# A change to a kernel

A Trainium2 kernel in Tile. Each change is traced through the code before it is run; then its result is given, and at the end why.

## The inputs

From the reference program:

~~~python
D_MODEL = 1024
BATCH = 1
SEQ = 512
DEPTH = 1
D_RNN = D_MODEL // 2
N_RNN_BLOCKS = 8
RNN_BLOCK = D_RNN // N_RNN_BLOCKS
CONV_WIDTH = 4
CONV_LEFT = 2
LRU_C = 8.0
N_ATTN_HEADS = 8
HEAD_DIM = 64
D_ATTN = N_ATTN_HEADS * HEAD_DIM
DILATED_PATTERNS = ((128, 1), (512, 4), (2048, 16))
Q_BLOCK = 128
N_BUCKETS = 32
MAX_DISTANCE = 1024
D_MIX = D_RNN + D_ATTN
D_IN = 2 * D_RNN + 3 * D_ATTN
D_FF = 4 * D_MODEL
EPS = 1e-6
NEG_INF = -1e30
kernel_name = "hybrid_rglru_dilated_attn_block"
_drawn_inputs = setup_inputs
def setup_inputs(seed: int = 0) -> dict:
    key = jax.random.key(seed)
    ks = jax.random.split(key, 24)
    f32 = jnp.float32
    def nrm(k, shape, s):
        return jax.random.normal(k, shape, f32) * s
    def gain(k, shape):
        return 1.0 + 0.02 * jax.random.normal(k, shape, f32)
    def lam(k):
        u = jax.random.uniform(k, (DEPTH, D_RNN), f32, minval=0.9, maxval=0.999)
        s = u ** (1.0 / LRU_C)
        return jnp.log(s) - jnp.log1p(-s)
    return {
        "x": jax.random.normal(ks[0], (BATCH, SEQ, D_MODEL), f32),
        "attn_norm_g": gain(ks[1], (DEPTH, D_MODEL)),
        "w_in": nrm(ks[2], (DEPTH, D_MODEL, D_IN), D_MODEL ** -0.5),
        "conv_w": nrm(ks[3], (DEPTH, CONV_WIDTH, D_RNN), CONV_WIDTH ** -0.5),
        "conv_b": nrm(ks[4], (DEPTH, D_RNN), 0.01),
        "lru_wa_fwd": nrm(ks[5], (DEPTH, N_RNN_BLOCKS, RNN_BLOCK, RNN_BLOCK), RNN_BLOCK ** -0.5),
        "lru_ba_fwd": nrm(ks[6], (DEPTH, D_RNN), 0.01),
        "lru_wx_fwd": nrm(ks[7], (DEPTH, N_RNN_BLOCKS, RNN_BLOCK, RNN_BLOCK), RNN_BLOCK ** -0.5),
        "lru_bx_fwd": nrm(ks[8], (DEPTH, D_RNN), 0.01),
        "lru_lam_fwd": lam(ks[9]),
        "lru_wa_bwd": nrm(ks[10], (DEPTH, N_RNN_BLOCKS, RNN_BLOCK, RNN_BLOCK), RNN_BLOCK ** -0.5),
        "lru_ba_bwd": nrm(ks[11], (DEPTH, D_RNN), 0.01),
        "lru_wx_bwd": nrm(ks[12], (DEPTH, N_RNN_BLOCKS, RNN_BLOCK, RNN_BLOCK), RNN_BLOCK ** -0.5),
        "lru_bx_bwd": nrm(ks[13], (DEPTH, D_RNN), 0.01),
        "lru_lam_bwd": lam(ks[14]),
        "rel_bias": nrm(ks[15], (N_BUCKETS, N_ATTN_HEADS), 0.5),
        "norm_rnn_g": gain(ks[16], (DEPTH, D_RNN)),
        "norm_attn_g": gain(ks[17], (DEPTH, D_ATTN)),
        "w_out": nrm(ks[18], (DEPTH, D_MIX, D_MODEL), D_MIX ** -0.5),
        "mlp_norm_g": gain(ks[19], (DEPTH, D_MODEL)),
        "w_up": nrm(ks[20], (DEPTH, D_MODEL, D_FF), D_MODEL ** -0.5),
        "w_down": nrm(ks[21], (DEPTH, D_FF, D_MODEL), D_FF ** -0.5),
        "final_norm_g": gain(ks[22], (D_MODEL,)),
    }
def setup_inputs(seed=0):
    import zlib
    import numpy as np
    out = dict(_drawn_inputs(seed))
    spreads = {}
    factors = {'lru_ba_fwd': 41.056,
     'lru_bx_fwd': 31.713,
     'lru_ba_bwd': 41.651,
     'lru_bx_bwd': 30.773,
     'norm_rnn_g': 74.933,
     'norm_attn_g': 79.315,
     'mlp_norm_g': 14.172,
     'final_norm_g': 22.615}
    for name, (base, spread) in spreads.items():
        noise = np.random.default_rng([zlib.crc32(name.encode()), seed]).standard_normal(out[name].shape)
        drawn = base * np.exp(spread * noise) if base else spread * noise
        out[name] = __import__('jax').numpy.asarray(drawn.astype(out[name].dtype))
    for name, factor in factors.items():
        out[name] = (out[name] * factor).astype(out[name].dtype)
    return out
~~~

## The kernel

This version passes the check below. Parts that the changes do not touch are left out, as marked.

~~~python
import math
from collections import deque
from contextlib import ExitStack
import numpy as np
import concourse.bass as bass
import concourse.tile as tile
from concourse import mybir
from concourse._compat import with_exitstack
from concourse.masks import make_identity
FT = mybir.dt.float32
FR = mybir.dt.float32r
AF = mybir.ActivationFunctionType
OP = mybir.AluOpType
P = 128
S = 512
D = 1024
# ... lines 17 to 50 left out
OSEQ = ("11", "s2", "s3", "s4", "21", "s1", "22")
# ... lines 52 to 60 left out
        half = window // (2 * dil)
        m += (rel % dil == 0) & (np.abs(rel) <= half * dil)
    nb = NBUCK // 2
    me = nb // 2
    n = np.abs(rel)
    nf = np.maximum(n, 1).astype(np.float32)
    large = me + (np.log(nf / np.float32(me)) / np.float32(math.log(MAXD / me))
                  * np.float32(nb - me)).astype(np.int32)
    large = np.minimum(large, nb - 1)
    bucket = np.where(rel > 0, nb, 0) + np.where(n < me, n, large)
    idx = (rel & 1) * S + (rel >> 1) + TH - 1
    keep = (m > 0) & (rel > 1 - S)
    pos = np.zeros((2 * S,), np.int64)
    pos[idx[keep]] = bucket[keep]
    logm = np.full((2 * S,), NEG, np.float32)
    logm[idx[keep]] = np.log(m[keep].astype(np.float64)).astype(np.float32)
    return np.concatenate([rel_bias[pos].T.reshape(P, NBC), np.tile(logm, NH).reshape(P, NBC)], axis=1)
@with_exitstack
def hybrid_kernel(ctx: ExitStack, tc, xw0, xw, xn, w_in, w_v, w_out, w_up, w_dn, gates, vecs, bias, fg, out):
    nc = tc.nc
    consts = ctx.enter_context(tc.tile_pool(name="consts", bufs=1))
    big = ctx.enter_context(tc.tile_pool(name="big", bufs=1))
    stream = ctx.enter_context(tc.tile_pool(name="stream", bufs=3))
    work = ctx.enter_context(tc.tile_pool(name="work", bufs=1))
    dram = ctx.enter_context(tc.tile_pool(name="dram", bufs=1, space=bass.MemoryType.DRAM))
    psum = ctx.enter_context(tc.tile_pool(name="psum", bufs=1, space=bass.MemoryType.PSUM))
    ctx.enter_context(tc.manual_schedule(engines={nc.tensor.engine, nc.scalar.engine, nc.vector.engine, nc.gpsimd.engine}))
    act = nc.scalar.activation
    stt = nc.vector.scalar_tensor_tensor
    NG = 25
    def g_(name, dt=FT, shape=(P, S)):
        return work.tile(list(shape), dt, name=name, tag="g", bufs=NG)
    def box(name, dt=FT):
        return work.tile([P, 8, S], dt, name=name, tag="g8", bufs=2)
    def twin(name):
        return work.tile([P, 2, S], FT, name=name, tag="g2", bufs=2)
    def small(name, w):
        return work.tile([P, w], FT, name=name, tag="sm%d" % w, bufs=8)
    def ps_(name, tag):
        return psum.tile([P, S], FT, name=name, tag=tag, bufs={"pj": 4, "gs": 2, "et": 2}[tag])
    def f(t):
        return t.bitcast(FT)
    vt = consts.tile([P, NVEC], FT, name="vt")
    def vec(n, i):
        return vt[:, VEC[n] + i:VEC[n] + i + 1]
    epsb = consts.tile([P, 1], FT, name="epsb")
    nc.vector.memset(epsb, EPS)
    ident = consts.tile([P, P], FT, name="ident")
    make_identity(nc, ident)
    mhalf = consts.tile([P, 4], FT, name="mhalf")
    nc.gpsimd.memset(mhalf, -0.5)
    warm = consts.tile([P, 1], FT, name="warm")
    act(warm, epsb, AF.Exp)
    pwarm = ps_("pwarm", "et")
    one = nc.const_aps.tensor(1.0, [P, P], FT)
    for _ in range(8):
        nc.tensor.matmul(pwarm[:, :P], lhsT=one, rhs=one, start=True, stop=True)
    def softplus_consts():
        ts, tt = nc.gpsimd.tensor_scalar, nc.gpsimd.tensor_tensor
        lam = vt[:, VEC["lam"]:VEC["lam"] + 8]
        e8, sp, z, z2, pl = [small(n, 8) for n in ("e8", "sp8", "z8", "z28", "pl8")]
        cneg = consts.tile([P, 8], FT, name="cneg")
# ... lines 123 to 130 left out
        tt(z, z, e8, op=OP.mult)
        tt(z2, z, z, op=OP.mult)
# ... lines 133 to 138 left out
        tt(pl, pl, z, op=OP.mult)
        ts(pl, pl, 2.0, None, op0=OP.mult)
        tt(sp, pl, sp, op=OP.add)
# ... lines 142 to 147 left out
    chunks.append(w_in[3])
    for ct in range(4, 8):
        chunks.append(w_in[ct])
    for kp in range(4):
        chunks.append(w_v[kp])
    for p in range(4):
        chunks.append(w_in[8 + p])
        chunks.append(w_in[12 + p])
    for n in range(2):
        for q in range(2):
            chunks.append(w_out[0, n, q])
    for n in OSEQ:
        chunks.append(("o", n))
    cu, cq, cd_ = {}, {}, []
    for h in range(2):
        for kind, f0 in up_steps(h):
            if kind == "n":
                cu[h, f0] = len(chunks)
                chunks.append(w_up[h * HF + f0])
            else:
                cq[h, f0, kind] = len(chunks)
                chunks.append((h, kind, f0, "u"))
        cd_.append(len(chunks))
        for a, b in (("11", "s1"), ("s2", "22"), ("s3", "21")):
# ... lines 172 to 176 left out
    st = {"rc": 0}
    def ublock(h, b, f):
        return w_up[h * HF + f + {"11": 0, "12": 1, "21": 2, "22": 3}[b]]
    def source(c):
        if not isinstance(c, tuple):
# ... lines 182 to 189 left out
    plain = deque(i for i, c in enumerate(chunks) if c is not None and not (isinstance(c, tuple) and (c[1][0] in "st" or c[0] == "o" and c[1] != "11")))
    def emit_dma():
        if plain:
            i = plain.popleft()
            r = stream.tile([P, 1024], FT, name="wraw", tag="wraw", bufs=3)
            nc.sync.dma_start(r, source(chunks[i]))
            raws[i] = r
    held, swap = {}, {}
# ... lines 198 to 201 left out
    def conv_hi(i):
        if i < len(chunks):
            i = swap.get(i, i)
            hi = stream.tile([P, 1024], FR, name="whi", tag="whi", bufs=4)
# ... lines 206 to 211 left out
    def remake(i):
        remade[i] = [g_("wlo", FR) for _ in range(2)]
# ... lines 214 to 217 left out
    def conv_lo(i):
        if i < len(chunks):
# ... lines 220 to 224 left out
            lo = stream.tile([P, 1024], FR, name="wlo", tag="wlo", bufs=4)
# ... lines 226 to 228 left out
            if isinstance(c, tuple) and c[0] == "o":
                return
            if isinstance(c, tuple) and len(c) == 4:
# ... lines 232 to 247 left out
            elif isinstance(c, tuple) and c[1][0] == "s":
                nxt = {"s1": ("s2", "22"), "s2": ("s4", "21")}.get(c[1])
                if nxt:
                    nc.gpsimd.dma_start(r, wblock(c[0], nxt[1], c[2]), accum_op=OP.add)
                    raws[cd_[c[0]] + {"s2": 2 * NQ + 2 * c[2], "s4": 6 * NQ + c[2]}[nxt[0]]] = r
# ... lines 253 to 264 left out
    def mm3(o, a, b, first, last, on=False):
# ... lines 266 to 272 left out
    h_hi = big.tile([P, KD, S], FR, name="h_hi", tag="bigA")
    h_lo = big.tile([P, KD, S], FR, name="h_lo", tag="bigB")
    XW, XG = S + 3 * P, S + KD
    ag = consts.tile([P, KD], FT, name="ag")
    xwt, w3, w3b = [], [], []
    for k in range(KD):
        if 4 <= k < 7:
            xwt.append(stream.tile([P, 1024], FT, name="wraw", tag="wraw", bufs=3)[:, :XW])
        else:
            xwt.append(work.tile([P, 1024], FT, name="tw", tag="tw", bufs=4)[:, :XW if k else XG + 3 * P])
# ... lines 283 to 293 left out
    def cvx(k):
        x, w = xwt[k][:, :S], xwt[k][:, S if k else XG:]
        g = ag[:, k:k + 1] if k else xwt[0][:, S:S + 1]
        if k == 0:
            w3b.extend([box("w3h", FR), box("w3l", FR)])
# ... lines 299 to 316 left out
        w3.append((hi, lo))
# ... lines 318 to 339 left out
    def wk(c, k):
        if c < 3 or (c, k) == (3, 0):
            return tuple(t[:, c * P:(c + 1) * P] for t in w3[k])
# ... lines 343 to 349 left out
        for tt in range(4):
            nc.tensor.transpose(pr[:, tt * P:(tt + 1) * P], cols(tt), ident)
        return pr
    def rstd_cols(ssc, n):
        v = small("rv", 4)
        nc.vector.tensor_scalar(v, ssc, 1.0 / n, EPS, op0=OP.mult, op1=OP.add)
        r = consts.tile([P, 4], FT, name="rcol_%d" % st["rc"])
        st["rc"] += 1
# ... lines 358 to 366 left out
        for tt in range(4):
# ... lines 368 to 386 left out
                for t in range(3):
                    nc.tensor.matmul(pxr[t], lhsT=wk(t, k)[a], rhs=hk(k)[b], start=i == 0 and k == 0, stop=False)
            if k == 0:
                mm3(pxr[3], wk(3, 0), hk(0), True, False)
            continue
        for t in range(3):
            mm3(pxr[t], wk(t, k), hk(k), False, k == KD - 1)
            if k == KD - 1 and t == 0:
                sqt = turned(sqx[0], "et")
    bt = consts.tile([P, 2 * NBC], FT, name="bt")
    nbd = dram.tile([NH, 2 * S], FT, name="nbd")
    def bias_prep():
        stt(bt[:, :NBC], bt[:, :NBC], -1.0, bt[:, NBC:], op0=OP.mult, op1=OP.subtract)
        nc.gpsimd.dma_start(bass.AP(tensor=nbd.tensor, offset=nbd.offset, ap=[[NBC, P], [1, NBC]]), bt[:, :NBC])
    tws = {}
    def load_tw(h, v):
        t = work.tile([P, 1024], FT, name="tw", tag="tw", bufs=4)[:, :2 * WN + TH + P]
        b = nbd.offset + h * 2 * S
        nc.sync.dma_start(t[:, WN:WN + TH + P], bass.AP(tensor=nbd.tensor, offset=b, ap=[[1, P], [1, TH + P]]))
        k = TH - WN - v
        nc.sync.dma_start(bass.AP(tensor=t.tensor, offset=t.offset, ap=[t.ap[0], [WN + TH + P, 2], [1, WN]]),
                          bass.AP(tensor=nbd.tensor, offset=b + S + k, ap=[[1, P], [P - 1 + v - k, 2], [1, WN]]))
        tws[h, v] = t
    def by_parity(t):
        return t.rearrange("p (s n) -> p s n", s=2)
    def in_turn(t):
        return t.rearrange("p (n s) -> p s n", s=2)
    halves = (slice(0, 64), slice(64, 128))
    xc, gt, gact = {}, {}, {}
    xrt = {}
    def conv_a(t, pp):
        xr = g_("xr")
        nc.vector.tensor_tensor(in_turn(xr), by_parity(pp), by_parity(rstd), op=OP.mult)
        if t == 0:
            xcb.append(box("xc"))
        c = xcb[0][:, t, :]
        act(c, xr, AF.Identity, scale=vec("w2", t), bias=vec("cb", t))
        xrt[t], xc[t] = xr, c
    def conv_b(t):
        xr, c = xrt.pop(t), xc[t]
        stt(c[:, 2:], xr[:, :S - 2], vec("w0", t), c[:, 2:], op0=OP.mult, op1=OP.add)
        stt(c[:, 1:], xr[:, :S - 1], vec("w1", t), c[:, 1:], op0=OP.mult, op1=OP.add)
        stt(c[:, :S - 1], xr[:, 1:], vec("w3", t), c[:, :S - 1], op0=OP.mult, op1=OP.add)
        xcs[t] = swapped(xcb[0][:, 4 + t, :], c)
    xcs, xcb = {}, []
    def swapped(o, t):
        for b in range(2):
            nc.sync.dma_start(o[halves[1 - b]], t[halves[b]])
        return o
    PG = ("gs", "et", "gs", "et", "pj", "pj", "pj", "gs", "et", "gs", "et", "pj", "pj", "pj", "pj", "gs")
    def lru_gates():
        tags = iter(PG)
        for t in range(4):
            for j in range(2):
                pg = [ps_("pg", next(tags)) for _ in range(2)]
                for d in range(2):
                    for b in range(2):
                        c = slice((2 * d + j) * DH, (2 * d + j + 1) * DH)
                        nc.tensor.matmul(pg[d][halves[b ^ d]], lhsT=gwr[t][halves[b], c], rhs=xc[t][halves[b]], start=True, stop=True)
                for d in range(2):
                    m = 2 * d + j
                    gact[t, m] = g_("ga")
                    act(gact[t, m], pg[d], AF.Sigmoid, bias=vec(("ba0", "bx0", "ba1", "bx1")[m], t))
    def lru_x(t):
        for m, x in ((1, xc[t]), (3, xcs.pop(t))):
            o = gact[t, m]
            nc.vector.tensor_tensor(o, o, x, op=OP.mult)
        del gwr[t], xc[t]
    lru_a, lab = {}, []
    def lru_exp(t):
        if not lab:
            lab.append(box("la"))
        for d in range(2):
            r = gact[t, 2 * d]
            a = lab[0][:, 2 * t + d, :]
            act(a, r, AF.Exp, scale=cneg[:, d * 4 + t:d * 4 + t + 1])
            act(r, r, AF.Tanh, scale=chalf[:, d * 4 + t:d * 4 + t + 1])
            lru_a[t, d] = a
    def lru_sqrt(t):
        for d in range(2):
            act(gact[t, 2 * d], gact[t, 2 * d], AF.Sqrt)
    def lru_gelu(t):
        act(gt[t], gt[t], AF.Gelu_apprx_tanh)
    def scan_ops(t):
        hs = []
        def one(d):
            def pre():
                r, ix, a = gact[t, 2 * d], gact.pop((t, 2 * d + 1)), lru_a[t, d]
                stt(r, a, 1.0, r, op0=OP.add, op1=OP.mult)
                nc.vector.tensor_tensor(ix, ix, r, op=OP.mult)
                hs.append(ix)
            def run():
                r, ix, a = gact.pop((t, 2 * d)), hs.pop(), lru_a.pop((t, d))
# ... lines 480 to 483 left out
                hs.append(r)
# ... lines 485 to 487 left out
        def pre1():
            keep = hs.pop()
            p1()
            hs.append(keep)
# ... lines 492 to 498 left out
    def scan_ops_end(t):
        def both():
            hs, g = scanned.pop(t), gt.pop(t)
# ... lines 502 to 508 left out
    def y_sq(y, half):
        t = g_("ysq")
        act(t, y, AF.Square)
        pend.setdefault(half, deque()).append(t)
# ... lines 513 to 518 left out
    def y_hi(k, y):
        ycat[k] = (g_("yh", FR), g_("yl", FR))
# ... lines 521 to 542 left out
    def gate_evac(t, p):
        g = g_("gt")
        nc.vector.tensor_tensor(g, p, rstd, op=OP.mult)
        gt[t] = g
# ... lines 547 to 624 left out
    for n, (k, tt) in enumerate(steps):
# ... lines 626 to 644 left out
    def s_hi(p, is_k):
        if is_k:
            pool, tag = (work, "kk") if p % 2 else (big, "bigD")
            kks[p] = pool.tile([P, 2, S + TH], FR, name="kk", tag=tag, bufs=1)
            t = kks[p][:, 0, :S]
        else:
            t = qs_[p, 0] = g_("qh", FR)
        act(t, raw[p, is_k], AF.Copy)
    def s_lo(p, is_k):
# ... lines 654 to 658 left out
        else:
            t = qs_[p, 1] = g_("ql", FR)
# ... lines 661 to 665 left out
    def att_s(p, us):
        for u in us:
            psq[p, u] = [ps_("ps", "pj" if u % 2 else "gs") for _ in range(2)]
        for i, (a, b) in enumerate(((0, 0), (0, 1), (1, 0))):
            for u in us:
                qt = QSEQ[u]
                w = {(0, 0): TH + TH - WN, (0, 1): 0, (1, 0): TH - WN, (1, 1): TH}[QT[qt]]
                for e, r in enumerate(halves):
                    nc.tensor.matmul(psq[p, u][e][:, :NK], lhsT=qs_[p, a][r, P * qt:P * qt + P], rhs=kks[p][r, b, w:w + NK], start=i == 0, stop=i == 2)
# ... lines 675 to 684 left out
            h = 2 * p + e
            t = ez[far][:, e, :] if p < 3 or u < 2 else g_("e")
            mn = small("mn", 1)
            x = t[:, :NK] if far else t[:, S - NK:]
            nc.vector.tensor_tensor_reduce(x, pss[e][:, :NK], tws[h, v][:, c0:c0 + NK], 1.0, 3.0e38, OP.add, OP.min, mn)
            act(x, x, AF.Exp, scale=-1.0, bias=mn, accum_out=zs[p][:, 4 * e + qt:4 * e + qt + 1])
            en[h][qt] = t
            if u in (1, 3):
                del tws[h, v]
        if u == 3:
            del qs_[p, 0], qs_[p, 1], kks[p]
    ez = [twin("e") for _ in range(2)]
    nc.gpsimd.memset(ez[0][:, :, :S - NK], 0.0)
    nc.gpsimd.memset(ez[1][:, :, NK:], 0.0)
    POS = (0, 2, 3, 1)
    turn, eb = {}, {}
    def at_(t, off, *dims):
        return bass.AP(tensor=t.tensor, offset=t.offset + off, ap=[list(t.ap[0])] + [list(d) for d in dims])
    def att_d(p, u):
        if u == 0:
            turn[p] = box("turn")
        qt = QSEQ[u]
        nc.vector.transpose(at_(turn[p], P // 4 * POS[qt], [P, 8], [1024, 4], [1, 32]), ez[QT[qt][1]])
    def att_m(p):
        t, b = turn.pop(p), box("ett")
        t, b = [x.rearrange("p (a c) n -> p a (c n)", c=2) for x in (t, b)]
        for i in range(4):
            for j in range(4):
                nc.sync.dma_start(b[32 * j:32 * j + 32, i, :], t[32 * i:32 * i + 32, j, :])
        eb[p] = b
    def blocks(jt):
        par, hj = jt // 2, jt % 2
        own = [(2 * (1 - par) + a, (P * hj if a else TH + P * hj)) for a in range(2)]
        oth = [(2 * par + a, (TH + P * hj if a else P * hj)) for a in range(2)]
        return (own + oth, slice(0, NK)) if hj else (oth + own, slice(S - NK, S))
    def att_t(h, jt):
        pt = ps_("pt", "et")
        bs = list(enumerate(blocks(jt)[0]))
        bs.pop(3 if jt % 2 else 0)
        for i, (qt, k) in bs:
            nc.tensor.transpose(pt[:, i * P:(i + 1) * P], en[h][qt][:, k:k + P], ident)
        if "t" not in et:
            et["t"] = box("ett")
        t = et[h, jt] = et["t"][:, 4 * (h % 2) + jt, :]
        c = slice(bs[0][0] * P, (bs[2][0] + 1) * P)
        act(t[:, c], pt[:, c], AF.Copy)
    def att_c(h, jt):
        hj = jt % 2
        qt = blocks(jt)[0][3 if hj else 0][0]
        c = slice(NK - 32, NK) if hj else slice(S - NK, S - NK + 32)
        nc.vector.transpose(et[h, jt][:, c], en[h][qt][:, c])
        if jt == 3:
            del en[h]
    def av_parts(jt):
        par, hj = jt // 2, jt % 2
        c = blocks(jt)[1]
        if par == hj:
            return [(c, c)]
        if hj:
            return [(slice(0, TH), slice(TH, S)), (slice(TH, NK), slice(0, WN))]
        return [(slice(TH, S), slice(0, TH)), (slice(S - NK, TH), slice(S - WN, S))]
    pav, zrow = {}, {}
    zd = dram.tile([4, 32, P], FT, name="zd")
    def att_z(p):
        rz, zt = [work.tile([P, 32], FT, name=n, tag="zt", bufs=3) for n in ("rz", "zt")]
        z = zs.pop(p)
        nc.vector.reciprocal(rz.rearrange("p (e r q) -> p e r q", e=2, r=4),
                             bass.AP(tensor=z.tensor, offset=z.offset, ap=[z.ap[0], [4, 2], [0, 4], [1, 4]]))
        nc.vector.transpose(zt, rz)
        nc.sync.dma_start(bass.AP(tensor=zd.tensor, offset=zd.offset + 32 * P * p, ap=[[32, 4], [P, 32], [1, 32]]), zt)
    def att_zd(p):
        zrow[p] = g_("zrow")
        for e in range(2):
            nc.sync.dma_start(zrow[p][halves[e]], bass.AP(tensor=zd.tensor, offset=zd.offset + 32 * P * p + 4 * S * e, ap=[[0, 16], [S, 4], [1, S]]))
    def att_y(p):
        y_add(1)
    at, osum, osp, yat = {}, {}, {}, {}
    tl, tr = slice(0, TH), slice(TH, S)
    def o_tiles(n):
        if n not in osp:
            osp[n] = (g_("oh", FR), g_("ol", FR))
        return osp[n]
    def o_src(n, k):
        return at[k][:, tl] if n == "11" else osum[n, k]
    def o_hi(n, k):
        act(o_tiles(n)[0][:, k * TH:(k + 1) * TH], o_src(n, k), AF.Copy)
    def o_lo(n, k):
        hi, lo = osp[n]
        c = slice(k * TH, (k + 1) * TH)
        nc.vector.tensor_tensor(lo[:, c], o_src(n, k), f(hi)[:, c], op=OP.subtract)
    def o_hi2(k):
        act(o_tiles(k)[0], at[2 + k], AF.Copy)
    def o_lo2(k):
        nc.vector.tensor_tensor(osp[k][1], at[2 + k], f(osp[k][0]), op=OP.subtract)
    osb = {}
    def o_sum(n, k):
        if n not in osb:
            osb[n] = g_("osum")
        o = osum[n, k] = osb[n][:, k * TH:(k + 1) * TH]
        a = at[k]
        if n == "s1":
            nc.vector.tensor_tensor(o, at[k + 2][:, tr], a[:, tr], op=OP.subtract)
        elif n == "s2":
            stt(o, a[:, tl], -1.0, osum["s1", k], op0=OP.mult, op1=OP.subtract)
        elif n == "s3":
            nc.vector.tensor_tensor(o, a[:, tl], a[:, tr], op=OP.subtract)
        else:
            stt(o, osum["s2", k], -1.0, at[k + 2][:, tl], op0=OP.mult, op1=OP.subtract)
    def o_part(w, tt, k):
        if w in ("21", "s4"):
            c = slice((w == "s4") * TH + tt * P, (w == "s4") * TH + (tt + 1) * P)
            return [t[:, c] for t in osp[k]]
        return [t[:, k * TH + tt * P:k * TH + (tt + 1) * P] for t in osp[w]]
    def ev_parts(p, e, jt):
        b, o = eb[p], pav[p][64 * e:64 * e + 64]
        h0 = 1 - jt % 2
        for n, qs in enumerate(((0, 3), (1, 2))):
# ... lines 802 to 805 left out
            else:
                a0 = 3 * h0
                yield at_(b, c + 1024 * a0, [1, 64]), at_(o, P * qs[0] + 32 * a0, [d, 2], [1, 32])
                k = 1 - qs.index(jt)
# ... lines 810 to 845 left out
        at[p] = g_("at")
        act(at[p], yat[p], AF.Copy, scale=vec("yg", 4 + p))
# ... lines 848 to 860 left out
    x1, x1n = {}, {}
    def wo_thunks():
# ... lines 863 to 885 left out
        st["wo"] = lambda tt: end(1, tt)
# ... lines 887 to 904 left out
    fillers.append(None)
# ... lines 906 to 910 left out
    def load_x():
        xb = big.tile([P, KD, S], FT, name="x1", tag="bigA")
        ws = big.tile([P, 4, 1024], FT, name="ws", tag="bigB")
        b12, b22, b21, s1 = [ws[:, i, :] for i in range(4)]
        tt = nc.vector.tensor_tensor
        def chunk(n, t):
            raws[C_WA + OSEQ.index(n)] = t
# ... lines 918 to 922 left out
        def sum1():
            tt(s1, b12, raws[C_WA], op=OP.add)
        def sum2():
            t = work.tile([P, 1024], FT, name="tw", tag="tw", bufs=4)
            tt(t, s1, b22, op=OP.add)
            chunk("s2", t)
            t4 = work.tile([P, 1024], FT, name="tw", tag="tw", bufs=4)
            chunk("s4", t4)
            more[1].append(lambda: tt(t4, t, b21, op=OP.add))
        def sum3():
            tt(b12, b12, b22, op=OP.add)
        for n, t in (("s3", b12), ("22", b22), ("21", b21), ("s1", s1)):
# ... lines 935 to 937 left out
        more.append([x_in(1, 0)])
        more.append([w_in(b22, "22")])
        more.append([sum1, x_in(2, 0), x_in(3, 0), w_in(b21, "21")])
        more.append([sum2, x_in(0, 1)])
        more.append([sum3, x_in(1, 1)])
        more.append([x_in(2, 1), x_in(3, 1)])
        more.append([emit_dma])
        more.append([emit_dma])
        more.append([emit_dma])
# ... lines 947 to 965 left out
            (1, 0, 2): [end(2)],
            (1, 1, 0): [sq_(2)], (1, 1, 2): [end(3)], (1, 1, 4): [add],
            (1, 3, 0): [sq_(3)], (1, 3, 2): [hi(0)], (1, 3, 3): [add, hi(1)], (2, 0, 2): [rnn_cols],
            (2, 0, 0): [lo(0), lo(1)], (2, 0, 4): [hi(2)],
            (2, 1, 2): [hi(3)], (2, 1, 4): [lo(2)], (2, 2, 3): [lo(3)]}
    for i in range(3):
        for key, (is_k, fn) in {(0, 2): (0, s_hi), (1, 0): (0, s_lo), (2, 2): (1, s_hi), (3, 0): (1, s_lo)}.items():
            plan.setdefault((i,) + key, []).append(lambda fn=fn, a=(i + 1, is_k): fn(*a))
    def beside(*key):
        for e in plan.pop(key, ()):
            e()
    for n in range(PRE):
        if n == 0:
            s_hi(0, 1)
            s_lo(0, 1)
        fill(1)
    assert not scans
    for key, fs in (((4, 1, 2), [(att_a, 2), (o_sum, "s1", 0), (o_sum, "s2", 0), (o_sum, "s3", 0), (o_sum, "s3", 1), (o_sum, "22", 0)]),
                    ((4, 2, 0), [(o_hi, "s2", 0), (o_hi, "11", 0)]), ((4, 2, 2), [(o_lo, "s2", 0), (o_lo, "11", 0)]),
                    ((4, 3, 0), [(att_q, 2), (o_hi, "11", 1), (o_hi, "s3", 0), (o_hi, "s3", 1)]), ((4, 3, 2), [(o_lo, "11", 1), (o_lo, "s3", 0)]),
                    ((4, 3, 4), [(att_y, 2), (o_lo, "s3", 1), (o_hi2, 0), (o_hi, "s1", 0), (o_hi, "22", 0)])):
        plan[key] = [op(*a) for a in fs]
    FILL = {(3, 0): (1, 1, 1, 0), (3, 1): (1, 1, 1, 0), (3, 2): (1, 1, 1, 0), (4, 0): (0, 1, 0, 0), (4, 1): (0, 1, 0, 1), (4, 2): (0, 1, 0, 0), (4, 3): (0, 1, 0, 0)}
    AVS = {(1, 2): (0,), (2, 2): (1,), (3, 2): (2,)}
    with tc.manual_schedule(engines={nc.sync.engine}):
        for i in range(5):
            for u in range(4):
                if i < 4:
                    for p in AVS.get((i, u), ()):
                        att_av(p, range(4))
                    if u % 2 == 0:
                        att_s(i, (u, u + 1))
                    if u == 2 and i < 3 or u == 0 and i:
                        for e in range(2):
                            load_tw(2 * (i + u // 2) + e, u // 2)
                if i == 4:
                    att_t(2 * i - 2, u)
                    att_t(2 * i - 1, u)
                if i < 4:
                    att_e(i, u)
                if i == 4:
                    att_c(2 * i - 2, u)
                    att_c(2 * i - 1, u)
                if u == 0 and i >= 1:
                    att_z(i - 1)
                beside(i, u, 0)
                fill(FILL.get((i, u), (1, 1, 1, 1))[0])
                beside(i, u, 1)
                fill(FILL.get((i, u), (1, 1, 1, 1))[1])
                if u == 1 and i >= 1:
                    att_zd(i - 1)
                for p in AVS.get((i, u), ()):
                    if p != 2:
                        att_y(p)
                beside(i, u, 2)
                fill(FILL.get((i, u), (1, 1, 1, 1))[2])
                beside(i, u, 3)
                fill(FILL.get((i, u), (1, 1, 1, 1))[3])
                if i < 3:
                    att_d(i, u)
                    if u == 3:
                        att_m(i)
                add_x()
                beside(i, u, 4)
    assert not plan and not more
    def load_t(half, n, f0):
        t = work.tile([P, 1024], FT, name="tw", tag="tw", bufs=4)
        nc.sync.dma_start(t, ublock(half, "12", f0))
        for b in {"t1": ("11",), "t2": ("11", "22"), "t3": ()}[n]:
            nc.gpsimd.dma_start(t, ublock(half, b, f0), accum_op=OP.add)
        raws[cq[half, f0, n]] = t
    hb, hm, po = {}, {}, {}
    OEND = {"11": (0, 0), "21": (0, 0), "s1": (1, 1), "22": (0, 1), "s2": (0, 1), "s3": (1, 1), "s4": (1, 0)}
    def wo_m(w, tt, k):
        b, tag = {"21": ("c", "pj"), "s1": ("b", "pj"), "22": ("b", "pj")}.get(w, ("a", "et"))
        new = w in ("11", "21", "s1")
        if new and tt == 0 and k == 0:
            po[b] = [ps_("pwo", tag) for _ in range(2)]
        hi, lo = splits[C_WA + OSEQ.index(w)]
        sl = slice(k * S, (k + 1) * S)
        mm3(po[b][tt], o_part(w, tt, k), (hi[:, sl], lo[k] if isinstance(lo, list) else lo[:, sl]), k == 0 and new, k == 1, True)
    def wo_x(w, tt):
        b = {"21": "c", "s1": "b", "22": "b"}.get(w, "a")
        i, n = OEND[w]
        g = 2 * i + tt
        if w in ("s4", "21", "s1", "22"):
            if n == 0 and tt == 0:
                st["x1n"] = twin("x1n")
            if w == "s1" and tt == 0:
                st["x1k"] = work.tile([P, 3, S], FT, name="x1n", tag="kk", bufs=1)
            x1n[g, n] = st["x1n"][:, tt, :] if n == 0 else g_("x1n") if g == 1 else st["x1k"][:, g and g - 1, :]
        stt(x1n.get((g, n), x1[g, n]), po[b][tt], (nrc if n else rc[1])[:, g:g + 1], x1[g, n], op0=OP.mult, op1=OP.add)
    def h2_t(k, tag):
        if not hb:
            hb["h"] = big.tile([P, KD, S], FR, name="h2h", tag="bigB")
            hb["l"] = [t[:, j, :] for c in ("bigC", "bigD") for t in (big.tile([P, KD // 2, S], FR, name="h2l", tag=c),) for j in range(KD // 2)]
        pt = ps_("pxt", tag)
        n, j = k // 4, k % 4
        for tt in range(4):
            nc.tensor.transpose(pt[:, tt * P:(tt + 1) * P], x1n[tt, n][:, j * P:(j + 1) * P], ident)
        act(hb["h"][:, k, :], pt, AF.Copy, scale=vec("mg", k))
        hm[k] = g_("hm")
        act(hm[k], pt, AF.Copy, scale=vec("mg", k))
    def h2_l(k):
        nc.vector.tensor_tensor(hb["l"][k], hm[k], f(hb["h"])[:, k, :], op=OP.subtract)
    fill(1)
    conv_lo(C_WA + 2)
    att_av(3, range(4))
    fill(1)
    o_sum("s1", 1)
    o_sum("s2", 1)
    o_hi("s2", 1)
    remake(C_WA + OSEQ.index("s4"))
    fill(1)
    att_y(3)
    rc[1] = rstd_cols(col_sums(ssy[1]), S)
    fill(4)
    remake(C_WA + OSEQ.index("21"))
    fill(len(fillers))
    nrc = consts.tile([P, 4], FT, name="nrc")
# ... lines 1086 to 1089 left out
    BES["11"].update({1: lambda: (o_lo("s2", 1), o_hi2(1), remake(C_WA + OSEQ.index("s1"))), 3: lambda: (st["wo"](2), o_lo2(0))})
    BES["s2"].update({1: lambda: conv_lo(C_WA + 3), 2: lambda: o_hi("s1", 1), 3: lambda: (conv_lo(C_WA + 4), o_lo2(1))})
    BES["s3"][3] = lambda: (conv_lo(C_WA + 5), st["wo"](3))
    BES["s4"].update({1: lambda: (o_lo("s1", 0), o_sum("22", 1)), 2: lambda: o_hi("22", 1)})
    BES["21"].update({1: lambda: o_lo("s1", 1), 3: lambda: conv_lo(C_WA + 7)})
    BES["s1"].update({1: lambda: (o_lo("22", 0), o_lo("22", 1), h2_t(0, "gs")), 2: lambda: h2_t(1, "gs"), 3: lambda: (conv_lo(C_WA + 8), h2_l(0))})
    BES["22"].update({1: lambda: (h2_t(2, "gs"), h2_l(1)), 2: lambda: (h2_t(3, "gs"), conv_lo(C_WA + 9)), 3: lambda: (h2_l(2), h2_l(3))})
    for w in OSEQ:
        for i in range(4):
            tt, k = i // 2, i % 2
            wo_m(w, tt, k)
            if k == 1:
                wo_x(w, tt)
            if i in BES[w]:
                BES[w][i]()
        if w in ("s3", "s4", "21"):
            load_t(0, {"s3": "t1", "s4": "t2", "21": "t3"}[w], 4)
    h2h, h2l = hb["h"], hb["l"]
    ssn = {}
    r2 = {}
    def x1_sq(tt, n):
        s = small("ssn", 1)
        scr = g_("scr")
        act(scr, x1n[tt, n], AF.Square, accum_out=s)
        ssn[tt, n] = s
        if n == 1:
            r = consts.tile([P, 1], FT, name="r2_%d" % tt)
            nc.vector.tensor_tensor(r, ssn[tt, 0], s, op=OP.add)
            nc.vector.tensor_scalar(r, r, 1.0 / D, EPS, op0=OP.mult, op1=OP.add)
            nc.vector.reciprocal(r, r)
            r2[tt] = r
    rb, opa, opsplit, opdone, opb = {}, {}, {}, set(), []
    def h2k(k):
        return (h2h[:, k, :], h2l[k])
    def up_pair(q):
        p = q % (HF // 4)
        if q < HF // 4 or not all((x, t) in rb_done for x in (p, q) for t in range(2)):
            if q >= HF // 4 or not all((p + HF // 4, t) in rb_done for t in range(2)):
                return
            q = p + HF // 4
        if not opb:
            opb.append(box("as"))
        for n, m in enumerate(("s1", "s2", "s3", "22")):
            opa[m, p] = opb[0][:, 4 * n + p, :] if n < 2 else g_("as")
        a11, a21, a12, a22 = rb[p, 0], rb.pop((p, 1)), rb[q, 0], rb[q, 1]
        e, s2, s3, s4 = [opa[n, p] for n in ("s1", "s2", "s3", "22")]
        def end():
            stt(s4, s2, -1.0, a12, op0=OP.mult, op1=OP.subtract)
            opdone.add(p)
        opq.append(lambda: nc.vector.tensor_tensor(e, a22, a21, op=OP.subtract))
        opq.append(lambda: stt(s2, a11, -1.0, e, op0=OP.mult, op1=OP.subtract))
        opq.append(lambda: nc.vector.tensor_tensor(s3, a11, a21, op=OP.subtract))
        opq.append(end)
    opq = deque()
    def op_next():
        if opq:
            opq.popleft()()
    rb_done = set()
    def up_evac(ff, p):
        q, c = ff // 2, slice((ff % 2) * TH, (ff % 2 + 1) * TH)
        for t in range(2):
            if (q, t) not in rb:
                rb[q, t] = g_("a")
            act(rb[q, t][:, c], p[:, t * TH:(t + 1) * TH], AF.Relu)
        if ff % 2:
            for t in range(2):
                nc.vector.tensor_tensor(rb[q, t], rb[q, t], rb[q, t], op=OP.mult)
                rb_done.add((q, t))
            up_pair(q)
    SUMS = ("t1", "t2", "t3", "22")
    hsd = [dram.tile([P, 1024], FT, name="hsd%d" % i) for i in range(4)]
    hsum, hsp = {}, {}
    left, right = slice(0, TH), slice(TH, S)
    def h_sums(k):
        m, c = k // 2, slice((k % 2) * TH, (k % 2 + 1) * TH)
        if k % 2 == 0:
            for n in SUMS:
                hsum[n, m] = g_("hsum")
        a, b = hm.pop(k), hm.pop(k + 4)
        e, s2, s3, s4 = [hsum[n, m][:, c] for n in SUMS]
        nc.vector.tensor_tensor(e, b[:, right], a[:, right], op=OP.subtract)
        stt(s2, a[:, left], -1.0, e, op0=OP.mult, op1=OP.subtract)
        nc.vector.tensor_tensor(s3, a[:, left], a[:, right], op=OP.subtract)
        stt(s4, b[:, left], -1.0, s2, op0=OP.mult, op1=OP.subtract)
        if k % 2:
            for i, n in enumerate(SUMS):
                nc.sync.dma_start(hsd[i][:, m * S:(m + 1) * S], hsum[n, m])
    HSEQ = [(n, m) for n in ("t1", "t2", "22", "t3") for m in range(2)]
    HJ = 20
    FGP = ((0, 32, 64, 128), (0, 32, 64, 96, 128))
    def h_load(i):
        n, m = HSEQ[i]
        if i == 6:
            st["hs"] = big.tile([P, 2, S], FT, name="hs", tag="bigA")
        hsum[n, m] = st["hs"][:, i - 6, :] if i >= 6 else g_("hs")
        nc.sync.dma_start(hsum[n, m], hsd[SUMS.index(n)][:, m * S:(m + 1) * S])
    def h_hi(n, m):
        i = HSEQ.index((n, m))
        if i == 0:
            st["hl"] = box("hl", FR)
        hsp[n, m] = (g_("hh", FR), st["hl"][:, i, :])
        act(hsp[n, m][0], hsum[n, m], AF.Copy)
    def h_lo(n, m):
        nc.vector.tensor_tensor(hsp[n, m][1], hsum.pop((n, m)), f(hsp[n, m][0]), op=OP.subtract)
    def h_part(kind, k):
        if kind in SUMS:
            c = slice((k % 2) * TH, (k % 2 + 1) * TH)
            return [x[:, c] for x in hsp[kind, k // 2]]
        k, c = {"11": (k, left), "21": (k + 4, left), "t4": (k + 4, right)}[kind]
        return [h2h[:, k, c], h2l[k][:, c]]
    pend_sq = deque()
    def quad_evac(kind, f0, bank, keep, on_act):
        q = f0 // 2
        a, b, c = bank["a"], bank.get("b"), bank.get("c")
        if kind in ("11", "t1", "t2"):
            keep[kind] = g_("v")
            act(keep[kind], c if kind == "t1" else a, AF.Copy)
            return
        key = {"t3": (q + 1, 1), "21": (q, 0), "t4": (q, 1), "22": (q + 1, 0)}.get(kind)
        if key is None:
            return
        r = rb[key] = g_("a")
        if kind == "t4":
            act(r, a, AF.Relu)
        else:
            x, y = {"t3": (keep.get("t1"), a), "21": (keep.get("11"), b), "22": (keep.get("t2"), c)}[kind]
            nc.vector.tensor_tensor(r, x, y, op=OP.add)
        def squared():
            if kind == "t4" and on_act:
                act(r, r, AF.Square)
            elif kind == "t4":
                nc.vector.tensor_tensor(r, r, r, op=OP.mult)
            elif on_act:
                act(r, r, AF.Relu, scale=1.0 if kind == "21" else -1.0)
                act(r, r, AF.Square)
            else:
                stt(r, r, 0.0, r, op0=OP.max if kind == "21" else OP.min, op1=OP.mult)
            rb_done.add(key)
            if (key[0], 1 - key[1]) in rb_done:
                up_pair(key[0])
        if on_act:
            pend_sq.append((st["step"] - (kind == "t4"), squared))
        else:
            squared()
    def a_parts(w, q):
        return {"11": lambda: rb[q, 0], "21": lambda: rb[q + HF // 4, 0], "s4": lambda: rb[q + HF // 4, 1]}.get(w, lambda: opa[w, q])()
    def a_hi(w, q):
        if w == "s1":
            t = work.tile([P, 1024], FR, name="tw", tag="tw", bufs=4)
            hi, lo = t[:, :S], t[:, S:]
        else:
            hi, lo = g_("ah", FR), g_("al", FR)
        act(hi, a_parts(w, q), AF.Copy)
        opsplit[w, q] = (hi, lo)
    def a_lo(w, q):
        hi, lo = opsplit[w, q]
        nc.vector.tensor_tensor(lo, a_parts(w, q), f(hi), op=OP.subtract)
        if w in ("s1", "s2", "s3", "22"):
            del opa[w, q]
        elif w == "11":
            del rb[q, 0]
        elif w == "21":
            del rb[q + HF // 4, 0]
        else:
            del rb[q + HF // 4, 1]
    sso, xf = {}, {}
    def fin_half(tt, n):
        s = small("sso", 1)
        scr = g_("scr")
        act(scr, x1n[tt, n], AF.Square, accum_out=s)
# ... lines 1260 to 1267 left out
    def fin(tt):
# ... lines 1269 to 1274 left out
        stt(o, x1n[tt, 0], r, fgt[0], op0=OP.mult, op1=OP.mult)
        nc.sync.dma_start(out_rows(tt)[:, 0:S], o)
    def fin_left(tt, p):
        x, sa, b = x1n[tt, 0], small("sso", 1), small("rf", 1)
# ... lines 1279 to 1284 left out
    def fin_right(tt, p, b):
        x, sb, r = x1n[tt, 0], small("sso", 1), small("rf", 1)
# ... lines 1287 to 1292 left out
        o = work.tile([P, D], FT, name="tw", tag="tw", bufs=4)
# ... lines 1294 to 1298 left out
            nc.sync.dma_start(rows[:, a:b], o[:, a:b])
    def fin_other(tt):
        fin_half(tt, 1)
        if tt == 3:
            act(sso[3, 1], sso[3, 1], AF.Identity, scale=1.0 / D, bias=epsb)
        if tt == 3:
            t = work.tile([P, D], FT, name="tw", tag="tw", bufs=4)
            xf[tt, "all"], xf[tt, 0], xf[tt] = t, t[:, :S], t[:, S:]
        else:
            xf[tt] = g_("xf")
        nc.vector.tensor_tensor(xf[tt], x1n[tt, 1], fgt[1], op=OP.mult)
    def load_s1(half, ts, qs=range(NQ)):
        for q in qs:
            t = ts[:, q, :]
            nc.sync.dma_start(t, wblock(half, "11", q))
            nc.gpsimd.dma_start(t, wblock(half, "12", q), accum_op=OP.add)
            raws[cd_[half] + 2 * q + 1] = t
    def load_s3(half, q):
        t = work.tile([P, 1024], FT, name="tw", tag="tw", bufs=4)
        nc.sync.dma_start(t, wblock(half, "12", q))
        nc.gpsimd.dma_start(t, wblock(half, "22", q), accum_op=OP.add)
        raws[cd_[half] + 4 * NQ + 2 * q] = t
    ts = None
    nr2 = {}
    for half in range(2):
        c0, cd = cu.get((half, 0)), cd_[half]
        rb_done.clear()
        opdone.clear()
        opb.clear()
        seq = chunks[cd:cd + 7 * NQ]
        todo = deque((w, q) for _, w, q in seq)
        start = 0
        if half == 0:
            start = 3
            pu = [ps_("pu", "pj") for _ in range(start)]
            for k in range(KD):
                if k == 1:
                    for j in range(4, 8):
                        h2_t(j, "gs" if j < 6 else "et")
                        h2_l(j)
                for i in range(start):
                    mm3(pu[i], wk(c0 + i, k), h2k(k), k == 0, k == KD - 1)
                    if i == 0:
                        feed(c0, k)
                if k in (2, 3, 4, 5):
                    h_sums(k - 2)
                if k == 6:
                    x1_sq(0, 0)
                if k in (5, 7):
                    h_hi("t1", k // 7)
                    h_lo("t1", k // 7)
            conv_hi(c0 + 4)
            conv_lo(c0 + 4)
            for i in (0, 1):
                up_evac(i, pu[i])
            conv_hi(c0 + 5)
            conv_lo(c0 + 5)
            up_evac(2, pu[2])
# ... lines 1357 to 1380 left out
        def up_step(kind, f0, late):
# ... lines 1382 to 1387 left out
            for n in range(8):
# ... lines 1389 to 1393 left out
                if n == 3 and pend_sq and pend_sq[0][0] < st["step"] - 1:
# ... lines 1395 to 1432 left out
        for kind, f0 in up_steps(half)[start:]:
            ready = set(opdone)
            st["step"] = st.get("step", 0) + 1
# ... lines 1436 to 1443 left out
        def add(src, i, tt, n):
            g = 2 * i + tt
            stt(x1n[g, n], src, (nr2 if n == 1 else r2)[g], x1n[g, n], op0=OP.mult, op1=OP.add)
        def evac(w, tt, p):
            if w == "11":
                add(p, 0, tt, 0)
            elif w == "s1":
                add(p, 1, tt, 1)
            elif w == "s2":
# ... lines 1453 to 1455 left out
            elif w == "s3":
# ... lines 1457 to 1461 left out
        def dmm(j, dst, tt, k2, c=slice(0, S), new=False):
# ... lines 1463 to 1465 left out
            ah, al = opsplit[w, q]
            tsl = slice(k2 * TH + tt * P, k2 * TH + (tt + 1) * P)
            mm3(dst[tt][:, c], (ah[:, tsl], al[:, tsl]), (hi[:, sl], lo[:, sl]), new or q == 0 and k2 == 0 and w in ("11", "s1", "21"), q == NQ - 1 and k2 == 1, True)
# ... lines 1469 to 1477 left out
        dtag = {"11": "gs", "s1": "et", "21": "pj"}
        dst = {}
        assert len(todo) <= 25
        for j in range(7 * NQ):
            _, w, q = seq[j]
            if q == 0:
                if w in dtag:
                    dst[w] = [ps_("pd", dtag[w]) for _ in range(2)]
                else:
                    dst[w] = dst["s1" if w == "22" else "11"]
# ... lines 1488 to 1495 left out
            if w == "s1":
                del opsplit[w, q]
# ... lines 1498 to 1547 left out
def kernel(**inputs):
# ... lines 1549 to 1588 left out
    for n, arr in arrs.items():
        feed["in_%s_dram" % n] = arr
        args.append(nc.dram_tensor("in_%s_dram" % n, arr.shape, mybir.dt.from_np(arr.dtype),
                                   kind="ExternalInput").ap())
    args.append(nc.dram_tensor("out_0_dram", (S, D), FT, kind="ExternalOutput").ap())
# ... lines 1594 to 1597 left out
~~~

## The check

Each version is built for the chip and then run in the instruction-level simulator with its race detector on. The run must end, and the outputs must be finite and agree with the reference within bounds. A version can fail by a data race, a semaphore race, a deadlock, NaN or inf, wrong values, a read of memory that it has not written, or a refusal by the build. The simulator fills memory that was never written with NaN and refuses most reads of bytes that still belong to an earlier tile. Tile gives a tile its slot at its first write; tiles of one tag take their slots in the order in which the code first writes them, while other ready work may be reordered; a deadlock over slots is found when the kernel is built.

## Change 1, to the kernel above

~~~diff
--- before.py
+++ after.py
@@ -87,11 +87,11 @@
     ctx.enter_context(tc.manual_schedule(engines={nc.tensor.engine, nc.scalar.engine, nc.vector.engine, nc.gpsimd.engine}))
     act = nc.scalar.activation
     stt = nc.vector.scalar_tensor_tensor
-    NG = 25
+    NG = 17
     def g_(name, dt=FT, shape=(P, S)):
         return work.tile(list(shape), dt, name=name, tag="g", bufs=NG)
     def box(name, dt=FT):
-        return work.tile([P, 8, S], dt, name=name, tag="g8", bufs=2)
+        return work.tile([P, 8, S], dt, name=name, tag="g8", bufs=3)
     def twin(name):
         return work.tile([P, 2, S], FT, name=name, tag="g2", bufs=2)
     def small(name, w):
@@ -412,7 +412,7 @@
     def in_turn(t):
         return t.rearrange("p (n s) -> p s n", s=2)
     halves = (slice(0, 64), slice(64, 128))
-    xc, gt, gact = {}, {}, {}
+    xc, gt, gact, gab = {}, {}, {}, []
     xrt = {}
     def conv_a(t, pp):
         xr = g_("xr")
@@ -445,7 +445,9 @@
                         nc.tensor.matmul(pg[d][halves[b ^ d]], lhsT=gwr[t][halves[b], c], rhs=xc[t][halves[b]], start=True, stop=True)
                 for d in range(2):
                     m = 2 * d + j
-                    gact[t, m] = g_("ga")
+                    if (t, m) == (0, 0):
+                        gab.append(box("ga"))
+                    gact[t, m] = gab[0][:, 4 * t + m, :] if t < 2 else g_("ga")
                     act(gact[t, m], pg[d], AF.Sigmoid, bias=vec(("ba0", "bx0", "ba1", "bx1")[m], t))
     def lru_x(t):
         for m, x in ((1, xc[t]), (3, xcs.pop(t))):
@@ -762,7 +764,10 @@
     tl, tr = slice(0, TH), slice(TH, S)
     def o_tiles(n):
         if n not in osp:
-            osp[n] = (g_("oh", FR), g_("ol", FR))
+            if not osp:
+                st["o"] = box("o", FR)
+            i = ("s2", "11", "s3", "s1", "22", 0, 1).index(n)
+            osp[n] = tuple(st["o"][:, 2 * i + j, :] for j in range(2)) if i < 4 else (g_("oh", FR), g_("ol", FR))
         return osp[n]
     def o_src(n, k):
         return at[k][:, tl] if n == "11" else osum[n, k]
@@ -1049,11 +1054,9 @@
         i, n = OEND[w]
         g = 2 * i + tt
         if w in ("s4", "21", "s1", "22"):
-            if n == 0 and tt == 0:
-                st["x1n"] = twin("x1n")
-            if w == "s1" and tt == 0:
-                st["x1k"] = work.tile([P, 3, S], FT, name="x1n", tag="kk", bufs=1)
-            x1n[g, n] = st["x1n"][:, tt, :] if n == 0 else g_("x1n") if g == 1 else st["x1k"][:, g and g - 1, :]
+            if not x1n:
+                st["x1n"] = box("x1n")
+            x1n[g, n] = st["x1n"][:, 4 * n + g, :]
         stt(x1n.get((g, n), x1[g, n]), po[b][tt], (nrc if n else rc[1])[:, g:g + 1], x1[g, n], op0=OP.mult, op1=OP.add)
     def h2_t(k, tag):
         if not hb:
@@ -1118,7 +1121,7 @@
             nc.vector.tensor_scalar(r, r, 1.0 / D, EPS, op0=OP.mult, op1=OP.add)
             nc.vector.reciprocal(r, r)
             r2[tt] = r
-    rb, opa, opsplit, opdone, opb = {}, {}, {}, set(), []
+    rb, opa, opsplit, opdone, opb, aset = {}, {}, {}, set(), [], {}
     def h2k(k):
         return (h2h[:, k, :], h2l[k])
     def up_pair(q):
@@ -1145,11 +1148,21 @@
         if opq:
             opq.popleft()()
     rb_done = set()
+    def a_tile(q, t):
+        if q < 2:
+            if q not in aset:
+                aset[q] = twin("a")
+            return aset[q][:, t, :]
+        if 2 * q + t < 7:
+            if 2 not in aset:
+                aset[2] = work.tile([P, 3, S], FT, name="a", tag="kk", bufs=1)
+            return aset[2][:, 2 * q + t - 4, :]
+        return g_("a")
     def up_evac(ff, p):
         q, c = ff // 2, slice((ff % 2) * TH, (ff % 2 + 1) * TH)
         for t in range(2):
             if (q, t) not in rb:
-                rb[q, t] = g_("a")
+                rb[q, t] = a_tile(q, t)
             act(rb[q, t][:, c], p[:, t * TH:(t + 1) * TH], AF.Relu)
         if ff % 2:
             for t in range(2):
@@ -1208,7 +1221,7 @@
         key = {"t3": (q + 1, 1), "21": (q, 0), "t4": (q, 1), "22": (q + 1, 0)}.get(kind)
         if key is None:
             return
-        r = rb[key] = g_("a")
+        r = rb[key] = a_tile(*key)
         if kind == "t4":
             act(r, a, AF.Relu)
         else:
@@ -1325,6 +1338,7 @@
         rb_done.clear()
         opdone.clear()
         opb.clear()
+        aset.clear()
         seq = chunks[cd:cd + 7 * NQ]
         todo = deque((w, q) for _, w, q in seq)
         start = 0
~~~

### Trace

1. The hunks in order.
   - `NG` goes from 25 to 17, and tag "g8" from 2 to 3 bufs.
   - A `gab` list is added. The gate tiles `gact[t, m]` for t < 2 become slices of a new box "ga".
   - `o_tiles` puts "s2", "11", "s3" and "s1" into a new box "o". The others stay in "g".
   - `x1n` leaves two "g2" twins, the "kk" trio and one "g" tile, and becomes one box.
   - `a_tile` takes q = 0, 1 from "g2" twins, (2,0), (2,1), (3,0) from a "kk" trio, and the rest from "g". Both evacuation functions call it, and `aset` is cleared per half.

2. Space. A "g" slot is 512*4 = 2048 bytes and a box slot is 8*2048 = 16384 bytes. Before: 25*2048 + 2*16384 = 83968. After: 17*2048 + 3*16384 = 83968. The twins are 4 KiB under "g2", unchanged. The new "kk" use is [P, 3, 512] = 6144 bytes, the shape the removed `x1k` had there. The total does not move, so no refusal for space follows.

3. Index ranges. `4 * t + m` with t = 0, 1 and m = 0..3 gives 0..7. For "o", i < 4 gives `2 * i + j` = 0..7. In `x1n`, `4 * n + g` runs 0..7. In `a_tile`, `2 * q + t - 4` gives 0, 1 for q = 2 and 2 for (3,0); (3,1) has 2q+t = 7 and goes to "g". All stay inside their tiles. "s4" and "21" do not reach `o_tiles`, since `o_part` takes both from `osp[k]`, with k = 0 and 1. The operands stay fp32 or fp32r SBUF slices, as legal as the standalone tiles.

4. Do the boxes find slots? The first writes run w3h, w3l, xc, ga, la, turn, ett and so on. "ga" can take a slot that w3h or w3l leaves, because `lru_gates` reads the conv output that follows the projection. "ga" may be held by the forward scan results into the attention loop. Lines 502 to 508, which name the y tile, are left out. Even so, turn and ett keep the two other slots once la is done, and `assert not scans` stands before the loop. This holds when slots come from a free pool.
   At the end "o", `et["t"]` and "x1n" make three. Then "x1n", "hl" and "as" make three, after "o" has had its last reader in the output projection. The second "as" needs only the first one's readers, which finish with half 0's down projection. No box shortage shows.

5. "g2" and "kk" in the MLP. The two "e" twins have their last readers in attention, and "kk" was last the odd-p K tile. Half 0 then takes `aset[0]`, `aset[1]` and the trio. Half 1 takes them again after half 0's `a_lo` calls. Clearing `aset` only drops Python names, and the readers are recorded. These close.

6. Question: is 17 enough for tag "g" where the up projection hands over to the down projection? D_FF = 4096 gives 32 row blocks, so HF = 16. Then q runs 0..7, `HF // 4` = 4 and NQ = 4. Each half makes 16 tiles `rb[q, t]`. Seven of them now live outside "g". The nine in "g" are (3,1) and all of q = 4..7.

7. Which of these die before the down projection? `up_pair` does `rb.pop((p, 1))` for p = 0..3 only. `rb[q, 0]` with q >= 4 is deleted in `a_lo` under "21", and `rb[q, 1]` with q >= 4 under the last `else` ("s4"). So the eight tiles for q = 4..7 stay live until the "21" and "s4" splits. The chunk order puts those from 4*NQ = 16 and 6*NQ = 24 on, as `cd_[half] + 4 * NQ + 2 * q` for "s3" and `6 * NQ + c[2]` for "s4" show.

8. `opa[m, p]` takes the "as" box for n < 2 ("s1", "s2") and `g_("as")` for "s3" and "22". Over p = 0..3 that is eight more "g" tiles. They are deleted only by `a_lo` for "s3" (positions 16 on) and "22" (from 2*NQ + 1 = 9). At the handover "g" therefore holds 8 + 8 = 16 of 17.

9. What must be written on top? Positions 0 and 2 of the down sequence are "11" for q = 0 and 1, with "s1" at 1. `a_hi` gives "s1" a "tw" tile, but "11" takes `g_("ah", FR), g_("al", FR)`, two "g" tiles each. `assert len(todo) <= 25` before the down loop requires at least three of the 28 entries to be taken already: 11/0, s1/0 and 11/1. That is four more "g" tiles, 20 in all. The split of "11" frees `rb[0, 0]` and `rb[1, 0]`, but these are now in twins, so they return nothing to "g".

10. Check against the version that passes. There "g" held `rb[0..3, 0]` (4), q = 4..7 (8), "s3"/"22" (8) and x1n for g = 1, n = 1 (1), which is 21. With four split tiles it is 25, less whatever "11" has already freed, and this matches `NG = 25`. The change removes 4 + 1 = 5 live tiles at this point, not 8. The other three moved tiles, (0,1), (1,1) and (2,1), are already dead there, so their new places lie idle.

11. Could timing save it? Suppose the queued `opq` work for p = 3 is still unwritten when the "11" splits start. Then "g" holds the eight q >= 4 tiles, (3,1), and six "s3"/"22" tiles for p = 0..2: 15. With the four split tiles it is 19, still above 17. The exact placement (lines 1395 to 1443 and 1488 to 1547) is left out. If still more of `opq` were postponed the count could drop, but the three taken splits and the live q >= 4 tiles are fixed by printed lines.

12. Who would free a slot? A split tile of "11" is released by the down matmuls, and TensorE runs its matmuls in program order, so they follow the up work. The vector and scalar queues run in the written order under `manual_schedule`. A write of `al` or of a "22" tile that waits for a slot blocks the later `a_lo` calls that would release "22", "s3" and q >= 4. The down matmul of 11/0 needs `al`, or stands behind evacuations that are themselves blocked. The waits close into a cycle, which the build meets as it assigns slots.

13. Attention, briefly. The "ga" box takes eight tiles' worth from "g", while of these eight at most the forward scan results of t = 0, 1 were live after the scans. The "g" tag is thus also tight with `qh`, `ql`, `yh`, `yl`, `at` and `zrow`. Left-out lines prevent a full count, but this is a second place for the same kind of failure.

14. Weighing. Indices, bytes and box slots hold. The slot demand on "g", 19 or 20 against 17 at the handover from up to down, does not. No value is misread, because each tile has its own tracked slot. The forecast is a deadlock over slots, found at build. The remaining doubt is how much of `opq` and the splits the unseen lines postpone.

Verdict before the run: it deadlocks (chance of passing: 14 in 100).

### Result

The version deadlocked.

~~~text
DeadlockException: Deadlock detected!
Tile hs_3760 (needed by I-3761, InstDMACopy from kernel.py::1198) is waiting for a slot of tag 'bigA' of pool 'big' (bufs=1); all of that tag's slots are held by ts_2714.
Tile al_3181 (needed by I-3186, InstTensorTensor from kernel.py::1259) is waiting for a slot of tag 'g' of pool 'work' (bufs=17); all of that tag's slots are held by a_2729, a_2799, a_2831, a_2939, a_3013, a_3049, a_3086, a_3128, ah_3180, as_2886, as_2887, as_2958, as_2959, as_3104, as_3105, as_3133, as_3134.
Tile wraw_3220 (needed by I-3221, InstDMACopy from kernel.py::195) is waiting for a slot of tag 'wraw' (without tag= or offset=, a tile's tag is its name) of pool 'stream' (bufs=3); all of that tag's slots are held by wraw_3034, wraw_3111, wraw_3175.
If the tiles on a line above must be live at the same time, raise bufs= for their tag or give some of them another tag.
  line 1608, in kernel: with _tile.TileContext(nc) as tc:
~~~

## Trying a fix

Steps 8 and 9 found this. The eight `a`, eight `as` and `ah_3180` fill the 17 slots of tag "g", so `al_3181` waits; `hs_3760` and `wraw_3220` wait likely in its wake. `a_tile` must move tiles still live there: q = 4, 5 and three `rb[q, 0]`.

~~~diff
--- before.py
+++ after.py
@@ -1150,12 +1150,12 @@
     rb_done = set()
     def a_tile(q, t):
-        if q < 2:
+        if q in (4, 5):
             if q not in aset:
                 aset[q] = twin("a")
             return aset[q][:, t, :]
-        if 2 * q + t < 7:
+        if t == 0 and 1 <= q < 4:
             if 2 not in aset:
                 aset[2] = work.tile([P, 3, S], FT, name="a", tag="kk", bufs=1)
-            return aset[2][:, 2 * q + t - 4, :]
+            return aset[2][:, q - 1, :]
         return g_("a")
     def up_evac(ff, p):
~~~

At the handover "g" holds `rb[0, 0]`, four tiles of q = 6, 7 and eight `as`: 13. Two "11" splits add four and free `rb[0, 0]`, so 16 of 17 remain. Space is unchanged and every index stays in 0..2. The "s2"/"22" splits could ask for 19, but the extra ones wait only for earlier matmuls. Unprinted lookahead, and the reload of `hs` for the second half, are the main risks. Chance of passing: 66 in 100.

The patched version deadlocked.

~~~text
DeadlockException: Deadlock detected!
Tile wraw_4543 (needed by I-4544, InstDMACopy from kernel.py::195) is waiting for a slot of tag 'wraw' (without tag= or offset=, a tile's tag is its name) of pool 'stream' (bufs=3); all of that tag's slots are held by wraw_4284, wraw_4319, wraw_4428.
Tile v_4518 (needed by I-4519, InstActivation from kernel.py::1219) is waiting for a slot of tag 'g' of pool 'work' (bufs=17); all of that tag's slots are held by a_4367, a_4443, a_4479, ah_4436, ah_4511, al_4437, al_4512, as_4276, as_4277, as_4349, as_4350, hh_3717, hh_3739, hh_3762, hh_3784, hh_3794, hh_3831.
If the tiles on a line above must be live at the same time, raise bufs= for their tag or give some of them another tag.
  line 1608, in kernel: with _tile.TileContext(nc) as tc:
~~~

### A second try, on top of the first

The first fault is gone: the message now stops at a `v` tile, likely in the second half's up projection, which it hid. There "g" holds three `a`, two `ah` and two `al`, four `as` and six `hh`: 3 + 4 + 4 + 6 = 17, so `v_4518` waits. `wraw_4543` likely waits in its wake. The first patch fell short: it gave the "kk" trio to `rb[1..3, 0]`. Two "11" splits are already made, so `a_lo` has deleted `rb[0, 0]` and `rb[1, 0]`, while the three listed `a`, likely of q = 6 and 7, live on to "21" and "s4". The left-out step order of this half likely writes those before q = 2 and 3. The repair must give the trio to q = 6 and 7 in that half and keep the first half's choice.

~~~diff
--- before.py
+++ after.py
@@ -1154,8 +1154,9 @@
                 aset[q] = twin("a")
             return aset[q][:, t, :]
-        if t == 0 and 1 <= q < 4:
+        kept = ((6, 0), (7, 0), (7, 1)) if half else ((1, 0), (2, 0), (3, 0))
+        if (q, t) in kept:
             if 2 not in aset:
                 aset[2] = work.tile([P, 3, S], FT, name="a", tag="kk", bufs=1)
-            return aset[2][:, q - 1, :]
+            return aset[2][:, kept.index((q, t)), :]
         return g_("a")
     def up_evac(ff, p):
~~~

With three of q = 6, 7 in the trio, the listed seventeen lose two or three, so `v_4518` and the next `v` find slots before the last `t2` splits free theirs. Indices stay in 0..2 and space is unchanged. The cost is `rb[1, 0]` back in "g" early in the second half, beside eight `hh` and four `as`, which may touch 17. The unprinted step order decides that, so real doubt remains. Chance of passing: 62 in 100.

The patched version passed the check.

The run confirms that 17 "g" slots and three boxes build and pass the check in both halves; the patched version was not run on a chip. It cures the fault; 17 slots, three boxes and the moved `ga`, `o` and `x1n` tiles stay, and only the choice of tiles in `a_tile` is remade. "The repair must give the trio to q = 6 and 7" overstates it: another choice may do. That the two splits were "11" and the order of steps were guesses at left-out lines. Slack is not shown.

## Why change 1 failed

A tile takes its slot at its first write, and that write waits while all slots of its tag are held; the message and the check's text give this rule. Cutting `bufs` to 17 is safe if, whenever all 17 slots are held and a write waits, some holder can be released without that write. Otherwise the waits close into a cycle. Before the change, 25 slots covered the handover: 21 live tiles and four split tiles, less whatever "11" has already freed.

The second fault follows the same rule at another point. The up projection of the second half holds `hh`, `as` and early split tiles together. It likely reaches its peak in another order of q than the first half. A tile parked outside "g" then saves a slot only if it is still live there. The first patch's `rb[1..3, 0]` serve the first half and likely not the second. Choosing the "kk" trio by `half` lets both halves build with 17 slots, as the pass shows.

On a chip. The build stops while the instructions are being ordered, so no program exists and nothing reaches a chip.

The trace in hindsight. The forecast was right. Step 8 decided it with "16 of 17", and steps 9 and 12 supplied the splits and the cycle. The 20 of step 9 and the 19 of step 11 are demands; the build stopped at the 18th tile. The result settles step 11's doubt: no late `opq` work saved the count. Step 13's attention shortage did not appear: the patched version keeps the "ga" box and 17 slots and passes. The trace counted the handover and not the up projection of the second half, where the second fault lay. Steps 4, 11 and 13 rested partly on left-out lines.

To carry over. When a change moves tiles out of a shared tag and cuts its `bufs`, count the tiles that must be live together at each busy point, not the tiles moved. One tile too many is harmless if a slot comes free without it, and a deadlock if not. Here, besides the `ga` and `o` tiles, which are dead by then, seven `a` tiles and one `x1n` tile left "g", but only five of these eight were live at the handover from up to down.
